# A change to a kernel

A Trainium2 kernel in raw Bass. Each change is traced through the code before it is run; then its result is given, and at the end why.

## The inputs

From the reference program:

~~~python
D_MODEL = 1024
BATCH = 1
SEQ = 512
DEPTH = 2
DEC_BATCH = 1
DEC_SEQ = 32
PAST_LEN = 256
CHUNK = 64
Q_BLOCK = 128
EPS = 1e-6
ROPE_BASE = 10000.0
F32 = jnp.float32
N_AB = DEPTH // 2
N_CD = DEPTH // 2
RET_HEADS = 4
RET_DK = 64
RET_DV = 128
SB_HEADS = 8
SB_DH = 64
BAND_HEADS = 8
BAND_DH = 64
BAND_CHUNKS = 8
BAND_WINDOW = BAND_CHUNKS * CHUNK
REL_CLIP = 128
SSD_HEADS = 8
SSD_P = 64
SSD_GROUPS = 2
SSD_N = 128
SSD_CONV = 4
SSD_INNER = SSD_HEADS * SSD_P
SSD_CONV_DIM = SSD_INNER + 2 * SSD_GROUPS * SSD_N
D_FF = 2816
RET_QK_W = RET_HEADS * RET_DK
RET_V_W = RET_HEADS * RET_DV
SB_W = SB_HEADS * SB_DH
BAND_W = BAND_HEADS * BAND_DH
AB_IN = 2 * RET_QK_W + 2 * RET_V_W + 3 * SB_W
AB_OUT = RET_V_W + SB_W
CD_IN = 3 * BAND_W + SSD_INNER + SSD_CONV_DIM + SSD_HEADS
CD_OUT = BAND_W + SSD_INNER
kernel_name = 'hybrid_streaming_encoder_step'
~~~

The reference program's inputs, by name, type and shape:

~~~text
x_prompt: float32 [1, 512, 1024]
x_sample: float32 [1, 32, 1024]
state_ret: float32 [1, 1, 4, 64, 128]
cache_sb_k: float32 [1, 1, 256, 8, 64]
cache_sb_v: float32 [1, 1, 256, 8, 64]
cache_band_k: float32 [1, 1, 256, 8, 64]
cache_band_v: float32 [1, 1, 256, 8, 64]
state_ssm: float32 [1, 1, 8, 64, 128]
state_conv: float32 [1, 1, 3, 1024]
norm_g: float32 [2, 3, 1024]
ffn_w_in: float32 [2, 2, 1024, 5632]
ffn_w_out: float32 [2, 2, 2816, 1024]
final_g: float32 [1024]
w_in_ab: float32 [1, 1024, 3072]
ret_gain: float32 [1, 512]
w_out_ab: float32 [1, 1024, 1024]
w_in_cd: float32 [1, 1024, 3080]
rel_bias: float32 [1, 8, 257]
conv_w: float32 [1, 4, 1024]
conv_b: float32 [1, 1024]
dt_bias: float32 [1, 8]
a_log: float32 [1, 8]
d_skip: float32 [1, 8]
ssd_gain: float32 [1, 512]
w_out_cd: float32 [1, 1024, 1024]
~~~

## The kernel

This version passes the check below. Parts that the changes do not touch are left out, as marked.

~~~python
from contextlib import ExitStack
import numpy as np
import concourse.bass as bass
from concourse import mybir
ALU = mybir.AluOpType
ACT = mybir.ActivationFunctionType
AXX = mybir.AxisListType.X
F32 = mybir.dt.float32
F32R = mybir.dt.float32r
P = 128
LP, LS = 512, 32
T = LP + LS
HT = T // 2
D = 1024
DC = D // P
# ... lines 16 to 18 left out
GC = FC // G
# ... lines 20 to 24 left out
SSD_H, SSD_P, SSD_G, SSD_N = 8, 64, 2, 128
TAPS = 4
TILES = LP // P
NORMS = 7
# ... lines 29 to 31 left out
C_ID, C_ONE, C_LE, C_GT, C_STRICT, C_NEGT, C_NEG1, C_ROT, C_MASKNEG, C_KDEC, C_QDEC = (
# ... lines 33 to 36 left out
P_NORM, P_FINAL, P_RET, P_SSD, P_CW, P_CB, P_DTB, P_ALOG, P_DSKIP, P_EPS = (
    0, 48, 56, 60, 64, 96, 104, 105, 106, 114)
NPAR = 116
# ... lines 40 to 59 left out
        half = slice(64 * (h % 2), 64 * (h % 2) + 64)
# ... lines 61 to 73 left out
def trunk(nc, ins, outs, ret_cdec):
    with ExitStack() as ctx:
        at = [(nc.sbuf_base + 63) // 64 * 64]
        def place(name, shape, dt, offset):
            return nc.alloc_sbuf_tensor_at(name, [P] + shape, dt, offset=offset)
# ... lines 79 to 86 left out
        a_at = at[0]
# ... lines 88 to 90 left out
        wraw = sb("wraw", [2, 2 * GC * P])
        const = sb("const", [NCONST])
        par = sb("par", [NPAR])
# ... lines 94 to 97 left out
        rstd = sb("rstd", [T])
# ... lines 99 to 102 left out
        tg = sb("tg", [2, T])
# ... lines 104 to 107 left out
        SC = DC * 0 + 2 * T * 4
# ... lines 109 to 135 left out
        dtn = place("dtn", [5, 40], F32, free_at + 27648)
# ... lines 137 to 139 left out
        zs = place("zs", [4, T], F32, a_at + 4 * SC)
        xs_n = place("xs_n", [5, 512], F32, a_at + 4 * SC + 8704)
        b_n = place("b_n", [5, 256], F32, a_at + 4 * SC + 18944)
        xpad = place("xpad", [2, 550], F32, a_at + 4 * SC + 24064)
        cacc = place("cacc", [547], F32, a_at)
# ... lines 145 to 150 stand in the diff
        ea = place("ea", [1], F32, ssum_at + 6400)
        seg = place("seg", [SSD_H, P], F32, tg_at)
        xd = place("xd", [512], F32, a_at)
        xw = place("xw", [512], F32, a_at + 2048)
        yn = place("yn", [512], F32, a_at + 4096)
# ... lines 156 to 167 left out
        ps = ctx.enter_context(nc.psum_tensor("ps", [P, 8, 512], F32))
        psf = ps[:].rearrange("p b n -> p (b n)")
        def bank(b, lo=0, hi=512, r0=0, r1=P):
            return ps[r0:r1, b, lo:hi]
        def pair(b):
            return ps[:, b:b + 2, 0:HT]
        def halves(ap):
            return ap.rearrange("p (a b) -> p a b", a=2)
        def sem(name):
            return ctx.enter_context(nc.semaphore(name))
        def C(at_, n=P, r0=0, r1=P):
            return const[r0:r1, at_:at_ + n]
        x_loaded = [sem(f"x_loaded{m}") for m in range(DC)]
        par_loaded, const_loaded, tab_loaded = sem("par_loaded"), sem("const_loaded"), sem("tab_loaded")
        cache_loaded, bt_loaded, cdc_loaded = sem("cache_loaded"), sem("bt_loaded"), sem("cdc_loaded")
        raw_loaded = [sem("raw_loaded0"), sem("raw_loaded1")]
        w_high = sem("w_high")
        w_split = [sem("w_split0"), sem("w_split1")]
        prod_done = [sem("prod_done0"), sem("prod_done1")]
        evac = [sem("evac0"), sem("evac1")]
        u_high, u_ready = sem("u_high"), sem("u_ready")
        first_loaded, ones_ready, ss_part = sem("first_loaded"), sem("ones_ready"), sem("ss_part")
        sq_done, ss_added, ss_total, rms_root, rstd_ready = (
            sem("sq_done"), sem("ss_added"), sem("ss_total"), sem("rms_root"), sem("rstd_ready"))
        sil_done, glu_done, act_high, act_ready = (
            sem("sil_done"), sem("glu_done"), sem("act_high"), sem("act_ready"))
        out_done = sem("out_done")
        y_ready = sem("y_ready")
        dve_step, act_step, pool_step = sem("dve_step"), sem("act_step"), sem("pool_step")
        conv_src, tp_done, tp_free = sem("conv_src"), sem("tp_done"), sem("tp_free")
        rot_src, rot_done, rot_free, rg_ready = sem("rot_src"), sem("rot_done"), sem("rot_free"), sem("rg_ready")
        rs_done, rs_att, ro_done, ro_evac, ro_sq, ro_ss, ro_root, ret_mix, cr_ready = (
            sem("rs_done"), sem("rs_att"), sem("ro_done"), sem("ro_evac"), sem("ro_sq"), sem("ro_ss"),
            sem("ro_root"), sem("ret_mix"), sem("cr_ready"))
        kt_done, kd_ready, st_done, st_ready = sem("kt_done"), sem("kd_ready"), sem("st_done"), sem("st_ready")
        qs_ready, skv_out = sem("qs_ready"), [sem("skv_out0"), sem("skv_out1")]
        rqk_ready, half_done, half_free = sem("rqk_ready"), sem("half_done"), sem("half_free")
        z_done, sb_ln, sb_sp, sb_high, cum_done, sb_w, so_done, so_mix = (
            sem("z_done"), sem("sb_ln"), sem("sb_sp"), sem("sb_high"), sem("cum_done"), sem("sb_w"),
            sem("so_done"), sem("so_mix"))
# ... lines 208 to 214 stand in the diff
        s_scaled, sst_ready, sst_loaded, yss_done, y_root, ssd_mix = (
            sem("s_scaled"), sem("sst_ready"), sem("sst_loaded"), sem("yss_done"), sem("y_root"), sem("ssd_mix"))
        bq_ready = sem("bq_ready")
        bs_done, b_max, b_exp, b_norm, bp_done, bp_copied, bo_done, band_mix, bt_masked = (
            sem("bs_done"), sem("b_max"), sem("b_exp"), sem("b_norm"), sem("bp_done"), sem("bp_copied"),
            sem("bo_done"), sem("band_mix"), sem("bt_masked"))
        y_sq, conv_left = sem("y_sq"), sem("conv_left")
        stages = []
        for f in range(2):
            stages += [(ins["wf_in"][f, 0], GC, DC), (ins["wf_out"][f, 0], DC // 2, GC),
                       (ins["wf_in"][f, 1], GC, DC), (ins["wf_out"][f, 1], DC // 2, GC)]
            if f == 0:
                stages += [(ins["w_ab"], 12, DC), (ins["w_abo"][0], DC // 2, DC // 2),
                           (ins["w_abo"][1], DC // 2, DC // 2)]
        for f in range(2, 4):
# ... lines 230 to 246 stand in the diff
        SECOND_AT = [6, 10, 15]
        FIRST_OUT = [p_ - 4 + sum(q < p_ for q in SECOND_AT) for p_ in range(BAND_N)]
        CD_CHUNKS = 12
        HALVES_AB, HALVES_CD = 10 + DC, 10 + DC + CD_CHUNKS
# ... lines 251 to 257 stand in the diff
                        body(2 * i + j, (first + j) % 2, i, j)
            if count % 2:
                body(count - 1, (first + count - 1) % 2, count // 2, 0)
        ctx.enter_context(nc.allow_non_contiguous_dma(reason="small tables"))
        block = ctx.enter_context(nc.Block())
# ... lines 263 to 272 stand in the diff
                if n == 0:
                    sp.dma_start(wraw[:, 0, 0:K * P], arr[0][:, 0:K * P]).then_inc(first_loaded, 16)
                    for m in range(1, DC, 2):
                        sp.dma_start(x[:, m, :], ins["x"][m]).then_inc(x_loaded[m], 16)
                    sp.dma_start(wraw[:, 0, K * P:2 * K * P], arr[0][:, K * P:2 * K * P]).then_inc(raw_loaded[0], 16)
                    sp.wait_ge(x_loaded[DC - 1], 16)
                    load(1, 1)
                    with sp.Fori(1, count // 2) as it:
# ... lines 281 to 292 stand in the diff
        def _(pool):
# ... lines 294 to 306 stand in the diff
                            pool.wait_ge(prod_done[s], (c0, c1)[s] + i)
                        pool.reg_add(high, high, 1)
                        raw = wraw[:, par_, s * K * P:(s + 1) * K * P]
                        nc.gpsimd.tensor_scalar(wh[:, s, 0:K * P], raw, 1.0, 1.0, ALU.mult,
                                                ALU.mult).then_inc(w_high, 1)
                        pool.wait_ge(w_high, pool.snap(high))
                        nc.gpsimd.tensor_tensor(wl[:, s, 0:K * P], raw, wh[:, s, 0:K * P].bitcast(F32),
                                                ALU.subtract).then_inc(w_split[s], 1)
# ... lines 315 to 324 left out
        def _(pe):
            def product(s, c, K, act_t, ready, base, k0=0, mixes=None, b0=0):
                pe.wait_ge(w_split[s], c + 1)
                if not isinstance(c, int) or c:
                    pe.wait_ge(evac[s], c)
                for k in range(K):
                    if ready is not None:
                        pe.wait_ge(ready, mixes[k] if mixes else base + k + 1)
                    for w, parts in ((wh, (0, 1)), (wl, (0,))):
                        for part in parts:
                            for half in range(2):
                                last = nc.tensor.matmul(
                                    bank(b0 + 2 * s + half, 0, HT), w[:, s, k * P:(k + 1) * P],
                                    act_t[:, k0 + k, part, half * HT:(half + 1) * HT],
                                    start=(k == 0 and w is wh and part == 0), stop=(k == K - 1 and w is wl))
                last.then_inc(prod_done[s], 1)
            def half_product(s, c, K, act_t, half, b):
                if half == 0:
                    pe.wait_ge(w_split[s], c + 1)
# ... lines 344 to 351 left out
            def sum_squares(n):
# ... lines 353 to 356 left out
                for half in range(2):
                    last = nc.tensor.matmul(bank(4 + half, 0, HT), C(C_ONE), ssum[:, half * HT:(half + 1) * HT],
# ... lines 359 to 365 stand in the diff
                    product(1, c1 + lo, K, act_t, ready, base)
                    if body:
                        body(0)
                    return
                with pe.Fori(lo, hi) as i:
                    product(0, c0 + i, K, act_t, ready, base)
                    product(1, c1 + i, K, act_t, ready, base)
# ... lines 373 to 384 stand in the diff
                    pe.wait_ge(u_ready, k + 1)
                    for w, parts in ((wh, (0, 1)), (wl, (0,))):
# ... lines 387 to 398 left out
                    last.then_inc(ss_part if k < K - 1 else ss_total, 1)
                product(1, c1, K, u, None, 0)
            def ffn(f, n):
                st = FFN_STAGE[f]
# ... lines 403 to 409 left out
                run(st + 3, a, act_ready, FC * f + GC)
            def turn_chunk(src, c, source, value):
                pe.wait_ge(source, value)
                pe.wait_ge(tp_free, c)
                for t in range(TILES):
# ... lines 415 to 421 stand in the diff
                pe.wait_ge(rot_src, c + 1)
# ... lines 423 to 609 left out
            def stick_out(p_, before):
# ... lines 611 to 614 left out
                else:
                    pe.wait_ge(evac[1], c1 + 12)
# ... lines 617 to 625 left out
            def stick_out_sample(p_, before):
# ... lines 627 to 629 left out
                for c in range(4):
                    for kt in range(3):
                        n = P if kt < 2 else LS
                        for hh in (2 * c, 2 * c + 1):
# ... lines 634 to 636 left out
                            last = nc.tensor.matmul(bank(6, c * LS, (c + 1) * LS, b, b + 64), v,
# ... lines 638 to 644 stand in the diff
                if half:
                    pe.wait_ge(half_free, len(chunks) + m + 1)
                elif m == 0:
                    pe.wait_ge(half_free, len(chunks))
                    pe.wait_ge(ret_mix, 4)
                else:
                    q = m - 1
                    pe.wait_ge(evac[q % 2], (r0, r1)[q % 2] + q // 2 + 1)
# ... lines 653 to 698 left out
            for p_ in range(2, LAST):
# ... lines 700 to 709 left out
                elif p_ == 7:
                    stick_out(6, 3)
            ret_product(14)
            stick_cum(LAST)
# ... lines 714 to 749 stand in the diff
                s, p_ = chunks[m]
                if n == 0:
                    pe.wait_ge(evac[0], c0 + 4)
                elif n == 2:
# ... lines 754 to 756 left out
                elif m:
                    s_, q_ = chunks[m - 1]
                    pe.wait_ge(evac[s_], (c0, c1)[s_] + q_ + 1)
# ... lines 760 to 783 left out
            def ssd_states(t):
                n = P if t < TILES else LS
# ... lines 786 to 791 stand in the diff
                    pe.wait_ge(sst_ready, 2 * t)
# ... lines 793 to 826 left out
            def band_s(n):
# ... lines 828 to 835 left out
                if t < TILES:
                    w = (t + 1) * P
                    for e in range(2):
                        r = slice(64 * e, 64 * e + 64)
# ... lines 840 to 846 stand in the diff
                            nc.tensor.matmul(bank(B + g, 0, PAST, 64 * i, 64 * i + 64), bqz[:, 2 * g + i, :, :],
# ... lines 848 to 872 left out
            def band_out(n):
# ... lines 874 to 885 left out
                else:
                    for cc in range(4):
                        for j in range(3):
                            m = P if j < 2 else LS
                            for e in range(2):
# ... lines 891 to 893 left out
                                last = nc.tensor.matmul(bank(1, cc * LS, (cc + 1) * LS, b, b + 64), v,
# ... lines 895 to 901 stand in the diff
                if half:
                    pe.wait_ge(half_free, HALVES_CD + m + 1)
                elif m == 0:
                    pe.wait_ge(evac[1], c1 + 10)
                    pe.wait_ge(ssd_mix, 4)
                else:
                    pe.wait_ge(evac[(m - 1) % 2], (o0, o1)[(m - 1) % 2] + (m - 1) // 2 + 1)
# ... lines 909 to 913 left out
            pe.wait_ge(evac[1], c1 + 4)
            pe.wait_ge(dtn_ready, 1)
# ... lines 916 to 935 left out
            for n in range(BAND_N):
# ... lines 937 to 942 left out
                    band_s(n + 2)
# ... lines 944 to 950 stand in the diff
            ffn(3, 5)
            sum_squares(6)
        @block.scalar
        def _(act):
# ... lines 955 to 959 left out
            act.dma_start(par[:], ins["par"]).then_inc(par_loaded, 16)
            for m in range(0, DC, 2):
                act.dma_start(x[:, m, :], ins["x"][m]).then_inc(x_loaded[m], 16)
            def square(n, m, wait_x):
                wait_x()
                if n == 0:
                    if m >= 2:
                        act.wait_ge(ss_part, m - 1)
                else:
                    act.wait_ge(ss_added, (DC - 1) * (n - 1) + (max(m - 2, 1) if m >= 2 else 0))
                nc.scalar.activation(sq[:, m % 2, :], x[:, m, :], ACT.Square).then_inc(sq_done, 1)
            def root(n):
                act.wait_ge(ss_total, n + 1)
                if n:
                    act.wait_ge(rstd_ready, n)
# ... lines 975 to 987 stand in the diff
                squares_after(FFN_STAGE[f] + 3, n + 1)
            turned = [0]
            def take_turned(dst, lo):
                act.wait_ge(tp_done, turned[0] + 1)
                nc.scalar.copy(dst[:, 0:TILES, lo:lo + P], bank(6).rearrange("p (t c) -> p t c", t=TILES))
                nc.scalar.copy(dst[0:LS, 4, lo:lo + P], bank(7, 0, P, 0, LS)).then_inc(tp_free, 1)
                turned[0] += 1
            for m in range(DC):
                square(0, m, lambda: act.wait_ge(x_loaded[m], 16))
            act.dma_start(const[:], ins["const"]).then_inc(const_loaded, 16)
            act.dma_start(tab[:], ins["tab"]).then_inc(tab_loaded, 16)
# ... lines 999 to 1001 left out
            act.dma_start(s0[:], ins["s_ret"]).then_inc(cache_loaded, 16)
            for c in range(4):
                take_turned(rv_n, c * P)
            for c in range(4):
# ... lines 1006 to 1012 stand in the diff
                nc.scalar.activation(rg[:, c, :], tg[:, s, :], ACT.Silu).then_inc(rg_ready, 1)
# ... lines 1014 to 1017 left out
            def ret_root(h):
                act.wait_ge(ro_ss, h + 2)
                nc.scalar.activation(rsq[:, h, 0:LP], bank(4), ACT.Sqrt,
                                     bias=par[:, P_EPS:P_EPS + 1], scale=1.0 / RET_DV).then_inc(ro_root, 1)
# ... lines 1022 to 1026 left out
            nc.scalar.activation(rsq[:, :, LP:T], bank(5, 0, P).rearrange("p (h q) -> p h q", h=RET_H), ACT.Sqrt,
                                 bias=par[:, P_EPS:P_EPS + 1], scale=1.0 / RET_DV).then_inc(ro_root, 1)
# ... lines 1029 to 1072 left out
            for p_ in range(LAST + 1):
# ... lines 1074 to 1076 left out
                if p_ == 0:
                    act.wait_ge(prod_done[1], c1 + 12)
                    act.dma_start(kc_t[:], ins["kc"]).then_inc(cache_loaded, 16)
                    act.dma_start(vc_n[:], ins["vc"]).then_inc(cache_loaded, 16)
# ... lines 1081 to 1083 left out
            squares_after(AB_OUT, 2)
            act.wait_ge(out_done, 16 * 6)
            ffn(1, 2)
            act.dma_start(bt[:], ins["bias"]).then_inc(bt_loaded, 16)
# ... lines 1088 to 1093 stand in the diff
                take_turned(bv_n, c * P)
            nc.scalar.activation(ea[0:8, :], par[0:8, P_ALOG:P_ALOG + 1], ACT.Exp).then_inc(a_neg, 1)
            act.wait_ge(dt_evac, 1)
            link(nc.scalar.activation(dtl[0:8, :], dtr[0:8, :], ACT.Abs))
            link(nc.scalar.activation(dtl[0:8, :], dtl[0:8, :], ACT.Exp, scale=-1.0))
            nc.scalar.activation(dtl[0:8, :], dtl[0:8, :], ACT.Ln, bias=par[0:8, P_EPS + 1:P_EPS + 2]).then_inc(dt_ln, 1)
            for c in range(8):
                s = c % 2
                act.wait_ge(conv_acc, c + 1)
                if c < 6:
                    act.wait_ge(tp_done, 12 + c - 1 if c >= 2 else 12)
# ... lines 1105 to 1120 stand in the diff
            def ssd_exps(t):
                n = P if t < TILES else LS
# ... lines 1123 to 1145 left out
            nc.scalar.activation(halves(rms[:]), pair(6), ACT.Sqrt, bias=par[:, P_EPS:P_EPS + 1],
                                 scale=1.0 / (SSD_H * SSD_P)).then_inc(y_root, 1)
# ... lines 1148 to 1196 left out
        def _(dve):
# ... lines 1198 to 1203 left out
            def split(dst_hi, dst_lo, src, hi_sem, hi_count, out_sem):
                V.tensor_scalar(dst_hi, src, 1.0, None, ALU.mult).then_inc(hi_sem, 1)
                dve.wait_ge(hi_sem, hi_count)
# ... lines 1207 to 1213 stand in the diff
            def add_squares(n, m):
                dve.wait_ge(sq_done, DC * n + m + 1)
                if m == 1:
                    if n:
                        dve.wait_ge(ss_total, n)
                    V.tensor_tensor(ssum[:], sq[:, 0, :], sq[:, 1, :], ALU.add).then_inc(ss_added, 1)
                elif m:
                    dve.wait_ge(ss_added, (DC - 1) * (n - 1) + m - 1)
                    V.tensor_tensor(ssum[:], ssum[:], sq[:, m % 2, :], ALU.add).then_inc(ss_added, 1)
            def inv_rms(n):
                dve.wait_ge(rms_root, n + 1)
# ... lines 1225 to 1231 stand in the diff
                    V.scalar_tensor_tensor(halves(x[:, m, :]), pair(b0 + 2 * s), factor, halves(x[:, m, :]), ALU.mult,
# ... lines 1233 to 1242 stand in the diff
                dve.wait_ge(prod_done[s], count)
                src = ps[0:rows, 2 * s:2 * s + 2, 0:HT]
                if factor is None:
                    V.tensor_tensor(halves(dst), src, halves(rstd[0:rows, :]), ALU.mult).then_inc(evac[s], 1)
                else:
                    V.scalar_tensor_tensor(halves(dst), src, factor, halves(rstd[0:rows, :]), ALU.mult,
                                           ALU.mult).then_inc(evac[s], 1)
            def ffn(f, n):
# ... lines 1251 to 1257 stand in the diff
                        scaled(1, c1 + i + 1, tg[:, 1, :])
                        dve.wait_ge(evac[1], c1 + i + 1)
                        dve.wait_ge(sil_done, done + i + 1)
                        V.tensor_tensor(tg[:, 1, :], tg[:, 1, :], sil[:], ALU.mult).then_inc(glu_done, 1)
# ... lines 1262 to 1266 left out
                    residual(st + 1, 0.5, n + 1 if g == 1 else None)
            V.memset(ones[:], 1.0).then_inc(ones_ready, 1)
            dve.wait_ge(par_loaded, 16)
            for m in range(DC):
# ... lines 1271 to 1277 stand in the diff
                for c in range(chunks):
                    s = c % 2
# ... lines 1280 to 1292 left out
            for c in range(4):
                s = c % 2
                scaled(s, count(4 + c // 2, s), tg[:, s, :])
                dve.wait_ge(evac[s], count(4 + c // 2, s))
                V.tensor_tensor(rqk[:, c, :], tg[:, s, :], tab[:, A_COS:A_COS + T], ALU.mult).then_inc(rot_src, 1)
# ... lines 1298 to 1406 left out
            def stick_mix_sample():
                dve.wait_ge(so_done, 3)
                src = bank(6, 0, P).rearrange("p (c q) -> p c q", c=4)
# ... lines 1410 to 1416 stand in the diff
                cols_ = slice(half * HT, (half + 1) * HT)
                if half:
                    dve.wait_ge(prod_done[s], (r0, r1)[s] + m // 2 + 1)
                else:
                    dve.wait_ge(half_done, len(chunks) + m + 1)
                V.scalar_tensor_tensor(x[:, m, cols_], bank(7, 0, HT), 1.0, x[:, m, cols_], ALU.mult,
                                       ALU.add).then_inc(evac[s] if half else half_free, 1)
# ... lines 1424 to 1504 left out
            residual(AB_OUT, 1.0, 2)
            ffn(1, 2)
# ... lines 1507 to 1526 stand in the diff
                X = xpad[:, s, :]
                dve.wait_ge(prod_done[s], count(p_, s))
                V.tensor_copy(X[:, 515:518], cs[:, c, :])
                V.tensor_tensor(X[:, 3:3 + HT], bank(2 * s, 0, HT), rstd[:, 0:HT], ALU.mult)
                V.tensor_tensor(X[:, 3 + HT:3 + LP], bank(2 * s + 1, 0, LP - HT), rstd[:, HT:LP], ALU.mult)
                V.tensor_tensor(X[:, 518:550], bank(2 * s + 1, LP - HT, HT), rstd[:, LP:T],
                                ALU.mult).then_inc(evac[s], 1)
                dve.wait_ge(evac[s], count(p_, s))
# ... lines 1535 to 1537 left out
                if c >= 1:
                    if c <= 6:
                        dve.wait_ge(conv_src, c)
                    else:
                        dve.wait_ge(conv_out, c - 4)
                link(V.tensor_scalar(cacc[:], X[:, 0:547], w[0], par[:, P_CB + c:P_CB + c + 1], ALU.mult, ALU.add))
                for i in range(1, TAPS):
                    last = V.scalar_tensor_tensor(cacc[:], X[:, i:i + 547], w[i], cacc[:], ALU.mult, ALU.add)
# ... lines 1546 to 1551 stand in the diff
                    dve.wait_ge(a_neg, 1)
                    V.tensor_scalar(dtda[32:40, :], dtda[0:8, :], ea[0:8, :], -1.0, ALU.mult,
                                    ALU.mult).then_inc(dt_ready, 1)
            chunks = [(s, p_) for p_ in range(4, 10) for s in range(2)]
            def part_evac(n):
# ... lines 1557 to 1560 left out
                if half:
                    dve.wait_ge(prod_done[s], count(p_, s))
                else:
                    dve.wait_ge(half_done, HALVES_AB + m + 1)
                V.scalar_tensor_tensor(dst, bank(4 if n == 1 else 0, 0, HT),
                                       DH ** -0.5 if m >= 4 and m % 2 == 0 else 1.0, rstd[:, cols_],
                                       ALU.mult, ALU.mult).then_inc(evac[s] if half else half_free, 1)
# ... lines 1568 to 1598 left out
            def ssd_sum(t):
# ... lines 1600 to 1607 left out
                V.tensor_tensor(yn[0:n, :], bank(5, 0, 512, 0, n), yn[0:n, :], ALU.add).then_inc(y_sum, 1)
# ... lines 1609 to 1612 left out
                V.tensor_tensor(S, bank(6), S, ALU.add).then_inc(sst_ready, 1)
                dve.wait_ge(sst_ready, 2 * t + 2)
            def ssd_gate(t):
                n = P if t < TILES else LS
                dve.wait_ge(yt_done, t + 1)
# ... lines 1618 to 1626 stand in the diff
            dve.wait_ge(conv_out, 4)
# ... lines 1628 to 1633 left out
            for t in range(TILES):
# ... lines 1635 to 1640 stand in the diff
                if t + 2 <= TILES:
# ... lines 1642 to 1650 stand in the diff
            ssd_sum(TILES)
            part_evac(17)
            ssd_gate(TILES)
# ... lines 1654 to 1657 left out
            def ssd_scale(c):
                link(V.scalar_tensor_tensor(zs[:, c, :], zs[:, c, :], par[:, P_SSD + c:P_SSD + c + 1], rms[:],
                                            ALU.mult, ALU.mult))
# ... lines 1661 to 1667 stand in the diff
                cols_ = slice(half * HT, (half + 1) * HT)
                if half:
                    dve.wait_ge(prod_done[s], (o0, o1)[s] + m // 2 + 1)
                else:
                    dve.wait_ge(half_done, HALVES_CD + m + 1)
                V.scalar_tensor_tensor(x[:, m, cols_], bank(0, 0, HT), 1.0, x[:, m, cols_], ALU.mult,
                                       ALU.add).then_inc(evac[s] if half else half_free, 1)
            def band_max(n):
# ... lines 1676 to 1683 left out
                for e in range(2):
                    bias = bt[:, 2 * c + e, (3 - t) * P:512] if t < TILES else bsm[:, e, :]
                    V.tensor_tensor_reduce(pr[n % 2][:, e, 0:w], bank(B + e, 0, w), bias, -1.0, 3e38,
                                           ALU.add, ALU.min, bst[:, n % 2, 0, e:e + 1]).then_inc(b_max, 1)
# ... lines 1688 to 1713 left out
            for n in range(BAND_N):
# ... lines 1715 to 1718 left out
                else:
# ... lines 1720 to 1726 stand in the diff
                if n == 4:
# ... lines 1728 to 1742 left out
def kernel(x_prompt, x_sample, state_ret, cache_sb_k, cache_sb_v, cache_band_k, cache_band_v,
# ... lines 1744 to 1755 left out
    par = np.zeros((P, NPAR), np.float32)
# ... lines 1757 to 1772 left out
                                 for g in range(G)]) for i in range(4)])
# ... lines 1774 to 1781 stand in the diff
    def vals(v):
        return np.ascontiguousarray(f(v)[0, 0].reshape(2, P, 512).transpose(1, 0, 2))
    ext = np.pad(f(rel_bias)[0][:, 1:257], ((0, 0), (0, 383)), mode="edge")
    idx = np.arange(P)[:, None] - np.arange(512)[None, :] + 511
    arrays = {
        "x": np.ascontiguousarray(xcat.T).reshape(DC, P, T),
        "const": const, "tab": tab, "par": par,
        "wf_in": wf_in, "wf_out": wf_out,
        "w_ab": pairs_of(f(w_in_ab)[0], ab, DC),
        "w_abo": np.stack([pairs_of(f(w_out_ab)[0][512 * i:512 * i + 512], list(range(DC)), DC // 2)
# ... lines 1792 to 1798 stand in the diff
        "s_ssm": np.ascontiguousarray(f(state_ssm)[0, 0].transpose(2, 0, 1)).reshape(P, 512),
        "conv": np.ascontiguousarray(f(state_conv)[0, 0].reshape(3, DC, P).transpose(2, 1, 0)),
        "bias_s": np.ascontiguousarray(ext[:, idx[0:LS, P:P + PAST + LS]].reshape(2, P, PAST + LS).transpose(1, 0, 2)),
        "bias": np.ascontiguousarray(ext[:, idx].transpose(1, 0, 2)),
# ... lines 1803 to 1808 left out
    ins = {k: nc.dram_tensor("in_" + k, v.shape, F32, kind="ExternalInput").ap() for k, v in arrays.items()}
# ... lines 1810 to 1814 left out
    rows = {k: o[k].reshape(512, T).T for k in ("sk", "sv", "bk", "bv")}
# ... lines 1816 to 1828 left out
~~~

## The check

Each version is built for the chip and then run in the instruction-level simulator with its race detector on. The run must end, and the outputs must be finite and agree with the reference within bounds. A version can fail by a data race, a semaphore race, a deadlock, NaN or inf, wrong values, a read of memory that it has not written, or a refusal by the build. The simulator fills memory that was never written with NaN and refuses most reads of bytes that still belong to an earlier tile.

## Change 1, to the kernel above

~~~diff
--- before.py
+++ after.py
@@ -145,6 +145,8 @@
         dtda = place("dtda", [T], F32, a_at + SC)
         dtl = place("dtl", [T], F32, a_at + SC + 2176)
         dtr = place("dtr", [T], F32, sil_at)
+        dtw = place("dtw", [DC * 32 + SSD_H], F32, a_at + 4 * SC)
+        dtp = place("dtp", [T], F32, a_at + 4 * SC + 1088)
         hl = place("hl", [SSD_H, P], F32, ssum_at)
         cbm = place("cbm", [SSD_G, P], F32, ssum_at + 4096)
         eg = place("eg", [2, 24], F32, ssum_at + 5120)
@@ -208,7 +210,8 @@
         conv_acc, conv_out, dt_evac, dt_ln, dt_ready, dtn_done, dtn_ready, a_neg = (
             sem("conv_acc"), sem("conv_out"), sem("dt_evac"), sem("dt_ln"), sem("dt_ready"), sem("dtn_done"),
             sem("dtn_ready"), sem("a_neg"))
-        z_silu = sem("z_silu")
+        z_silu, dtw_ready, dt_part, dt_scaled, dt_sum = (
+            sem("z_silu"), sem("dtw_ready"), sem("dt_part"), sem("dt_scaled"), sem("dt_sum"))
         g_done, g_exp, cb_done, hl_ready, seg_done, seg_exp, m_ready, xw_ready, y_done, y_sum, yt_done, yz_done = (
             sem("g_done"), sem("g_exp"), sem("cb_done"), sem("hl_ready"), sem("seg_done"), sem("seg_exp"),
             sem("m_ready"), sem("xw_ready"), sem("y_done"), sem("y_sum"), sem("yt_done"), sem("yz_done"))
@@ -230,17 +233,15 @@
             stages += [(ins["wf_in"][f, 0], GC, DC), (ins["wf_out"][f, 0], DC // 2, GC),
                        (ins["wf_in"][f, 1], GC, DC), (ins["wf_out"][f, 1], DC // 2, GC)]
             if f == 2:
-                stages += [(ins["w_bv"], 2, DC), (ins["w_dt"], 1, DC), (ins["w_cd"], 10, DC),
+                stages += [(ins["w_bv"], 2, DC), (ins["w_cd"], 10, DC),
                            (ins["w_cdo"][0], DC // 2, DC // 2), (ins["w_cdo"][1], DC // 2, DC // 2)]
         STAGE = {}
-        pairs, slot = 0, [0, 0]
+        pairs = 0
         for n, (arr, count, K) in enumerate(stages):
-            lone = arr is ins["w_dt"]
-            STAGE[n] = (pairs, slot[0], slot[1], count, K, lone)
+            STAGE[n] = (pairs, pairs, pairs, count, K)
             pairs += count
-            slot = [slot[0] + count, slot[1] + (0 if lone else count)]
-        FFN_STAGE = [0, 7, 11, 20]
-        AB_IN, AB_RET, AB_OUT, CD_V, CD_DT, CD_IN, CD_SSD, CD_OUT = 4, 5, 6, 15, 16, 17, 18, 19
+        FFN_STAGE = [0, 7, 11, 19]
+        AB_IN, AB_RET, AB_OUT, CD_V, CD_IN, CD_SSD, CD_OUT = 4, 5, 6, 15, 16, 17, 18
         BAND = [(c, t) for c in range(3) for t in range(TILES)] + [(3, TILES)] + [(3, t) for t in range(TILES)]
         BAND_N = len(BAND)
         IN_AT = {0: 20, 1: 21, 2: 22, 3: 23}
@@ -251,7 +252,7 @@
         HEADS = list(range(4)) + [SB_H] + list(range(4, SB_H))
         LAST = SB_H
         def pairs_loop(eng, n, body):
-            first, _, _, count, _, _ = STAGE[n]
+            first, _, _, count, _ = STAGE[n]
             if count >= 2:
                 with eng.Fori(0, count // 2) as i:
                     for j in range(2):
@@ -263,10 +264,9 @@
         @block.sync
         def _(sp):
             for n, (arr, count, K) in enumerate(stages):
-                first, c0, c1, _, _, lone = STAGE[n]
-                width = (1 if lone else 2) * K * P
+                first, c0, c1, _, _ = STAGE[n]
                 def load(i, par_, *_):
-                    sp.dma_start(wraw[:, par_, 0:width], arr[i]).then_inc(raw_loaded[par_], 16)
+                    sp.dma_start(wraw[:, par_, 0:2 * K * P], arr[i]).then_inc(raw_loaded[par_], 16)
                 def load_after(i, par_, *_):
                     sp.wait_ge(w_split[1], c1 + i - 1)
                     load(i, par_)
@@ -281,12 +281,6 @@
                         for j in range(2):
                             load_after(2 * it + j, j)
                     load_after(count - 1, (count - 1) % 2)
-                elif n == CD_IN:
-                    for i in range(count):
-                        if i == 1:
-                            sp.wait_ge(w_split[0], c0)
-                        sp.wait_ge(w_split[1], c1 + max(i - 1, 0))
-                        load(i, (first + i) % 2)
                 else:
                     pairs_loop(sp, n, load_after)
         @block.gpsimd
@@ -294,13 +288,12 @@
             high = ctx.enter_context(pool.register("highs"))
             pool.reg_mov(high, 0)
             for n, (arr, count, K) in enumerate(stages):
-                first, c0, c1, _, _, lone = STAGE[n]
-                per = 1 if lone else 2
+                first, c0, c1, _, _ = STAGE[n]
                 def split(i, par_, it, j):
                     start = n == 0 and isinstance(i, int) and i == 0
                     if not start:
                         pool.wait_ge(raw_loaded[par_], 16 * ((first + j) // 2 + 1 + it))
-                    for s in range(per):
+                    for s in range(2):
                         if start:
                             pool.wait_ge((first_loaded, raw_loaded[0])[s], 16)
                         if not isinstance(i, int) or (c0, c1)[s] + i:
@@ -359,7 +352,7 @@
                                             start=True, stop=True)
                 last.then_inc(ss_total, 1)
             def run(stage, act_t, ready, base, lo=0, hi=None, body=None):
-                _, c0, c1, count, K, _ = STAGE[stage]
+                _, c0, c1, count, K = STAGE[stage]
                 hi = count if hi is None else hi
                 if hi - lo == 1:
                     product(0, c0 + lo, K, act_t, ready, base)
@@ -373,12 +366,12 @@
                     if body:
                         body(i - lo)
             def first_pair(stage, n):
-                _, c0, c1, _, K, _ = STAGE[stage]
+                _, c0, c1, _, K = STAGE[stage]
                 product(0, c0, K, u, u_ready, DC * n)
                 sum_squares(n)
                 product(1, c1, K, u, u_ready, DC * n)
             def opening():
-                _, c0, c1, _, K, _ = STAGE[0]
+                _, c0, c1, _, K = STAGE[0]
                 pe.wait_ge(w_split[0], 1)
                 pe.wait_ge(ones_ready, 1)
                 for k in range(K):
@@ -415,7 +408,7 @@
                     nc.tensor.transpose(bank(6, t * P, (t + 1) * P), src[:, t * P:(t + 1) * P], C(C_ID))
                 nc.tensor.transpose(bank(7, 0, P, 0, LS), src[:, LP:T], C(C_ID)).then_inc(tp_done, 1)
             ffn(0, 0)
-            _, c0, c1, count, _, _ = STAGE[AB_IN]
+            _, c0, c1, count, _ = STAGE[AB_IN]
             def turn_value(s, pair_, c):
                 turn_chunk(tg[:, s, :], c, evac[s], (c0, c1)[s] + pair_ + 1)
             def rotate(c):
@@ -638,7 +631,7 @@
                                                     W[0:n, at_:at_ + LS], start=(kt == 0), stop=(kt == 2),
                                                     skip_group_check=True)
                 last.then_inc(so_done, 1)
-            _, r0, r1, _, KR, _ = STAGE[AB_RET]
+            _, r0, r1, _, KR = STAGE[AB_RET]
             def ret_product(j):
                 m, half = j // 2, j % 2
                 s, c = m % 2, (r0, r1)[m % 2] + m // 2
@@ -714,36 +707,47 @@
             ret_product(15)
             stick_out(LAST, 4)
             pe.wait_ge(sb_w, LAST + 1)
-            _, c0, c1, count, K, _ = STAGE[AB_OUT]
+            _, c0, c1, count, K = STAGE[AB_OUT]
             for i in range(count):
                 for s in range(2):
                     product(s, (c0, c1)[s] + i, K, a, so_mix, 0, 4, [3, 3, 4, 5])
             ffn(1, 2)
             ffn(2, 3)
             first_pair(CD_V, 4)
-            _, c0, c1, _, _, _ = STAGE[CD_V]
+            _, c0, c1, _, _ = STAGE[CD_V]
             turn_value(0, 0, 8)
             product(0, c0 + 1, DC, u, None, 0)
             turn_value(1, 0, 9)
             product(1, c1 + 1, DC, u, None, 0)
             turn_value(0, 1, 10)
-            product(0, STAGE[CD_DT][1], DC, u, None, 0)
+            pe.wait_ge(dtw_ready, 1)
+            for half in range(2):
+                for k in range(DC):
+                    g = 32 * (k % 4)
+                    last = nc.tensor.matmul(bank(4 + half, 0, HT, g, g + 32), dtw[:, k * 32:(k + 1) * 32],
+                                            x[:, k, half * HT:(half + 1) * HT], start=(k < 4), stop=(k >= 4))
+            last.then_inc(dt_part, 1)
+            _, c0, c1, _, _ = STAGE[CD_IN]
+            def turn_conv(c):
+                turn_chunk(tg[:, c % 2, :], 12 + c, conv_src, c + 1)
+            product(0, c0, DC, u, None, 0)
             turn_value(1, 1, 11)
-            _, c0, c1, _, _, _ = STAGE[CD_IN]
-            def turn_conv(s, c):
-                turn_chunk(tg[:, s, :], 12 + c, conv_src, c + 1)
-            product(0, c0, DC, u, None, 0)
+            pe.wait_ge(dt_scaled, 1)
+            for half in range(2):
+                last = nc.tensor.matmul(bank(4 + half, 0, HT, 0, SSD_H), dtw[:, DC * 32:DC * 32 + SSD_H],
+                                        dtp[:, half * HT:(half + 1) * HT], start=True, stop=True)
+            last.then_inc(dt_sum, 1)
             for c in range(1, 8):
                 product(c % 2, (c0, c1)[c % 2] + c // 2, DC, u, None, 0)
-                if c < 7:
-                    turn_conv((c - 1) % 2, c - 1)
-            pe.wait_ge(dt_ready, 1)
-            pe.wait_ge(tp_free, 18)
-            for t in range(5):
-                n = P if t < TILES else LS
-                last = nc.tensor.transpose(bank(6, 40 * t, 40 * t + 40, 0, n), dtda[0:40, t * P:t * P + n],
-                                           C(C_ID, 40, 0, 40))
-            last.then_inc(dtn_done, 1)
+                if c >= 2:
+                    turn_conv(c - 2)
+                if c == 6:
+                    pe.wait_ge(dt_ready, 1)
+                    for t in range(5):
+                        n = P if t < TILES else LS
+                        last = nc.tensor.transpose(bank(5, 40 * t, 40 * t + 40, 0, n), dtda[0:40, t * P:t * P + n],
+                                                   C(C_ID, 40, 0, 40))
+                    last.then_inc(dtn_done, 1)
             chunks = [(s, p_) for p_ in range(4, 10) for s in range(2)]
             def part(n):
                 m, half = n // 2, n % 2
@@ -786,6 +790,7 @@
                 r = slice(t * P, t * P + n)
                 if t == 0:
                     pe.wait_ge(evac[0], c0 + 5)
+                    pe.wait_ge(tp_free, 18)
                 if t in (0, TILES):
                     pe.wait_ge(sst_loaded, 17)
                 if t:
@@ -840,7 +845,7 @@
                         last = nc.tensor.matmul(bank(B + e, 0, w), bq_t[r, c, t * P:(t + 1) * P], bk_t[r, c, 0:w],
                                                 start=True, stop=True)
                 else:
-                    pe.wait_ge(cdc_loaded, 64)
+                    pe.wait_ge(cdc_loaded, 80)
                     pe.wait_ge(bq_ready, 1)
                     for g in range(2):
                         for i in range(2):
@@ -895,7 +900,7 @@
                                                         pt[0:m, h // 4, at_:at_ + LS], start=(j == 0), stop=(j == 2),
                                                         skip_group_check=True)
                 last.then_inc(bo_done, 1)
-            _, o0, o1, _, KO, _ = STAGE[CD_SSD]
+            _, o0, o1, _, KO = STAGE[CD_SSD]
             def ssd_product(j):
                 m, half = j // 2, j % 2
                 s, c = m % 2, (o0, o1)[m % 2] + m // 2
@@ -944,7 +949,7 @@
                 band_out(n)
                 if n in SECOND_AT:
                     ssd_product(FIRST_OUT[n] + 1)
-            _, c0, c1, count, K, _ = STAGE[CD_OUT]
+            _, c0, c1, count, K = STAGE[CD_OUT]
             for i in range(count):
                 for s in range(2):
                     product(s, (c0, c1)[s] + i, K, a, band_mix, 0, 4, [4, 4, 4, 5], 2)
@@ -975,13 +980,17 @@
                 nc.scalar.activation(halves(rms[:]), pair(4), ACT.Sqrt, bias=par[:, P_EPS:P_EPS + 1],
                                      scale=1.0 / D).then_inc(rms_root, 1)
             def squares_after(stage, n):
-                _, c0, c1, _, _, _ = STAGE[stage]
+                _, c0, c1, _, _ = STAGE[stage]
                 for m in range(DC):
-                    square(n, m, lambda: act.wait_ge(evac[m % 2], (c0, c1)[m % 2] + m // 2 + 1))
+                    act.wait_ge(evac[m % 2], (c0, c1)[m % 2] + m // 2 + 1)
+                    if n < NORMS - 1:
+                        nc.scalar.activation(u[:, m, 0, :], x[:, m, :], ACT.Identity,
+                                             scale=par[:, P_NORM + 8 * n + m:P_NORM + 8 * n + m + 1]).then_inc(u_high, 1)
+                    square(n, m, lambda: None)
             def ffn(f, n):
                 root(n)
                 for g in range(G):
-                    _, c0, _, _, _, _ = STAGE[FFN_STAGE[f] + 2 * g]
+                    _, c0, _, _, _ = STAGE[FFN_STAGE[f] + 2 * g]
                     with act.Fori(0, GC) as i:
                         act.wait_ge(evac[0], c0 + i + 1)
                         nc.scalar.activation(sil[:], tg[:, 0, :], ACT.Silu).then_inc(sil_done, 1)
@@ -1006,7 +1015,7 @@
                 act.wait_ge(evac[c % 2], STAGE[AB_IN][1 + c % 2] + 2 + c // 2 + 1)
                 act.dma_start(outs["sv"][c], tg[:, c % 2, :]).then_inc(skv_out[c % 2], 16)
                 take_turned(sv_n, c * P)
-            _, c0, c1, _, _, _ = STAGE[AB_IN]
+            _, c0, c1, _, _ = STAGE[AB_IN]
             for c in range(4):
                 p_, s = 6 + c // 2, c % 2
                 act.wait_ge(evac[s], (c0, c1)[s] + p_ + 1)
@@ -1088,6 +1097,7 @@
             ffn(2, 3)
             root(4)
             act.dma_start(cs[:], ins["conv"]).then_inc(cdc_loaded, 16)
+            act.dma_start(dtw[:], ins["w_dt"]).then_inc(cdc_loaded, 16)
             for c in range(4):
                 act.wait_ge(evac[c % 2], STAGE[CD_V][1 + c % 2] + c // 2 + 1)
                 act.dma_start(outs["bv"][c], tg[:, c % 2, :]).then_inc(skv_out[c % 2], 16)
@@ -1105,16 +1115,17 @@
                     dst = tg[:, s, :]
                     nc.scalar.activation(dst[:, 0:LP], cacc[:, 0:LP], ACT.Silu)
                     nc.scalar.activation(dst[:, LP:T], cacc[:, LP + 3:LP + 3 + LS], ACT.Silu).then_inc(conv_src, 1)
-                    take_turned(xs_n if c < 4 else b_n, (c % 4) * P)
                     if c >= 4:
                         nc.scalar.copy(bc_t[:, c - 4, :], dst).then_inc(conv_out, 1)
                 else:
                     dst = bc_t[:, c - 4, :]
                     nc.scalar.activation(dst[:, 0:LP], cacc[:, 0:LP], ACT.Silu)
                     nc.scalar.activation(dst[:, LP:T], cacc[:, LP + 3:LP + 3 + LS], ACT.Silu).then_inc(conv_out, 1)
+                if 1 <= c < 7:
+                    take_turned(xs_n if c < 5 else b_n, ((c - 1) % 4) * P)
             act.dma_start(outs["conv"], cnew[:]).then_inc(conv_left, 16)
             act.dma_start(sst[:, 1, :], ins["s_ssm"]).then_inc(sst_loaded, 16)
-            _, c0, c1, _, _, _ = STAGE[CD_IN]
+            _, c0, c1, _, _ = STAGE[CD_IN]
             def gate_silu(c):
                 act.wait_ge(evac[c % 2], (c0, c1)[c % 2] + 4 + c // 2 + 1)
                 nc.scalar.activation(zs[:, c, :], zs[:, c, :], ACT.Silu).then_inc(z_silu, 1)
@@ -1207,7 +1218,8 @@
                 V.tensor_tensor(dst_lo, src, dst_hi.bitcast(F32), ALU.subtract).then_inc(out_sem, 1)
             def norm_chunk(n, m):
                 g = par[:, P_NORM + 8 * n + m:P_NORM + 8 * n + m + 1]
-                V.tensor_scalar(u[:, m, 0, :], x[:, m, :], g, None, ALU.mult).then_inc(u_high, 1)
+                if n == 0:
+                    V.tensor_scalar(u[:, m, 0, :], x[:, m, :], g, None, ALU.mult).then_inc(u_high, 1)
                 dve.wait_ge(u_high, DC * n + m + 1)
                 V.scalar_tensor_tensor(u[:, m, 1, :], x[:, m, :], g, u[:, m, 0, :].bitcast(F32), ALU.mult,
                                        ALU.subtract).then_inc(u_ready, 1)
@@ -1225,7 +1237,7 @@
                 V.reciprocal(rstd[:], rms[:]).then_inc(rstd_ready, 1)
                 dve.wait_ge(rstd_ready, n + 1)
             def residual(stage, factor, n=None, b0=0):
-                _, c0, c1, _, _, _ = STAGE[stage]
+                _, c0, c1, _, _ = STAGE[stage]
                 for m in range(DC):
                     s, c = m % 2, (c0, c1)[m % 2] + m // 2 + 1
                     dve.wait_ge(prod_done[s], c)
@@ -1233,10 +1245,10 @@
                                            ALU.add).then_inc(evac[s], 1)
                     if n is not None:
                         dve.wait_ge(evac[s], c)
+                        if m:
+                            add_squares(n, m - 1)
                         if n < NORMS - 1:
                             norm_chunk(n, m)
-                        if m:
-                            add_squares(n, m - 1)
                 if n is not None:
                     add_squares(n, DC - 1)
             def scaled(s, count, dst, factor=None, rows=P):
@@ -1251,7 +1263,7 @@
                 inv_rms(n)
                 for g in range(G):
                     st = FFN_STAGE[f] + 2 * g
-                    _, c0, c1, _, _, _ = STAGE[st]
+                    _, c0, c1, _, _ = STAGE[st]
                     done = FC * f + GC * g
                     with dve.Fori(0, GC) as i:
                         scaled(0, c0 + i + 1, tg[:, 0, :])
@@ -1271,7 +1283,7 @@
                 dve.wait_ge(x_loaded[m], 16)
                 norm_chunk(0, m)
             ffn(0, 0)
-            _, c0, c1, _, _, _ = STAGE[AB_IN]
+            _, c0, c1, _, _ = STAGE[AB_IN]
             def count(p_, s):
                 return (c0, c1)[s] + p_ + 1
             def values(p0, chunks, turned0, leave0):
@@ -1410,7 +1422,7 @@
                 link(V.tensor_scalar(a[:, 4:8, 0, LP:T], src, 1.0, None, ALU.mult))
                 V.tensor_tensor(a[:, 4:8, 1, LP:T], src, a[:, 4:8, 0, LP:T].bitcast(F32),
                                 ALU.subtract).then_inc(so_mix, 1)
-            _, r0, r1, _, _, _ = STAGE[AB_RET]
+            _, r0, r1, _, _ = STAGE[AB_RET]
             def ret_add(j):
                 m, half = j // 2, j % 2
                 s = m % 2
@@ -1507,20 +1519,21 @@
             dve.wait_ge(bt_loaded, 16)
             V.memset(bt[0:64, :, 448:512], NEG).then_inc(bt_masked, 1)
             ffn(2, 3)
-            _, c0, c1, _, _, _ = STAGE[CD_V]
+            _, c0, c1, _, _ = STAGE[CD_V]
             inv_rms(4)
+            dve.wait_ge(cdc_loaded, 32)
+            dtw3 = dtw[:, 0:DC * 32].rearrange("p (k h) -> p k h", k=DC)
+            V.tensor_tensor(dtw3, dtw3, par[:, P_NORM + 8 * 4:P_NORM + 8 * 5].unsqueeze(2).broadcast_to([P, DC, 32]),
+                            ALU.mult).then_inc(dtw_ready, 1)
             values(0, 4, 8, 2)
-            cdt = STAGE[CD_DT][1] + 1
-            dve.wait_ge(cdc_loaded, 16)
-            scaled(0, cdt, dtr[0:8, :], rows=8)
-            dve.wait_ge(evac[0], cdt)
-            V.tensor_scalar(dtr[0:8, :], dtr[0:8, :], par[0:8, P_DTB:P_DTB + 1], None, ALU.add).then_inc(dt_evac, 1)
+            dve.wait_ge(dt_part, 1)
+            V.tensor_tensor(halves(dtp[:]), pair(4), halves(rstd[:]), ALU.mult).then_inc(dt_scaled, 1)
             V.memset(xpad[:, :, 0:3], 0.0)
             link(V.memset(dtda[:], 0.0))
             for s in range(2):
                 dve.wait_ge(skv_out[s], 16 * 4)
             dve.wait_ge(tp_done, 12)
-            _, c0, c1, _, _, _ = STAGE[CD_IN]
+            _, c0, c1, _, _ = STAGE[CD_IN]
             for c in range(8):
                 s = c % 2
                 p_ = c // 2
@@ -1546,6 +1559,14 @@
                     if i < TAPS - 1:
                         link(last)
                 last.then_inc(conv_acc, 1)
+                if c == 0:
+                    dve.wait_ge(dt_sum, 1)
+                    V.tensor_scalar(halves(dtr[0:SSD_H, :]), ps[0:SSD_H, 4:6, 0:HT], par[0:8, P_DTB:P_DTB + 1], None,
+                                    ALU.add).then_inc(dt_evac, 1)
+                if c == 6:
+                    dve.wait_ge(dtn_done, 1)
+                    V.tensor_copy(dtn[:, 0:TILES, :], bank(5, 0, 160).rearrange("p (t c) -> p t c", t=TILES))
+                    V.tensor_copy(dtn[0:LS, 4, :], bank(5, 160, 200, 0, LS)).then_inc(dtn_ready, 1)
                 if c == 2:
                     dve.wait_ge(dt_ln, 1)
                     link(V.scalar_tensor_tensor(dtda[0:8, :], dtr[0:8, :], 0.0, dtl[0:8, :], ALU.max, ALU.add))
@@ -1618,9 +1639,6 @@
                 V.tensor_tensor(zs[:, :, t * P:t * P + n], bank(7).rearrange("p (c r) -> p c r", c=4)[:, :, 0:n],
                                 zs[:, :, t * P:t * P + n], ALU.mult).then_inc(yz_done, 1)
             part_evac(0)
-            dve.wait_ge(dtn_done, 1)
-            V.tensor_copy(dtn[:, 0:TILES, :], bank(6, 0, 160).rearrange("p (t c) -> p t c", t=TILES))
-            V.tensor_copy(dtn[0:LS, 4, :], bank(6, 160, 200, 0, LS)).then_inc(dtn_ready, 1)
             dve.wait_ge(dtn_ready, 1)
             ssd_gates(0)
             part_evac(1)
@@ -1635,6 +1653,9 @@
                 part_evac(3 * t + 4)
                 ssd_sum(t)
                 part_evac(3 * t + 5)
+                if t == 1:
+                    dve.wait_ge(z_silu, 4)
+                    ssd_gate(0)
                 ssd_inputs(t + 1)
                 part_evac(3 * t + 6)
                 ssd_matrix(t + 1)
@@ -1642,9 +1663,6 @@
                     ssd_gates(t + 2)
                 if t == 0:
                     link(V.memset(bqz[:], 0.0))
-                if t == 1:
-                    dve.wait_ge(z_silu, 4)
-                    ssd_gate(0)
                 if t:
                     ssd_gate(t)
             part_evac(16)
@@ -1661,7 +1679,7 @@
                 link(V.tensor_scalar(a[:, c, 0, :], zs[:, c, :], 1.0, None, ALU.mult))
                 V.tensor_tensor(a[:, c, 1, :], zs[:, c, :], a[:, c, 0, :].bitcast(F32),
                                 ALU.subtract).then_inc(ssd_mix, 1)
-            _, o0, o1, _, _, _ = STAGE[CD_SSD]
+            _, o0, o1, _, _ = STAGE[CD_SSD]
             def ssd_add(j):
                 m, half = j // 2, j % 2
                 s = m % 2
@@ -1720,7 +1738,7 @@
                     ssd_add(FIRST_OUT[n])
                 if n + 2 < BAND_N:
                     if BAND[n + 2][1] == TILES:
-                        dve.wait_ge(cdc_loaded, 64)
+                        dve.wait_ge(cdc_loaded, 80)
                     band_max(n + 2)
                 if n < 4:
                     ssd_scale(n)
@@ -1774,8 +1792,9 @@
     ab = [4, 5, 6, 7, 20, 21, 22, 23, 0, 1, 2, 3, 8, 9, 10, 11] + list(range(12, 20))
     cd = list(range(16, 24)) + list(range(12, 16)) + [0, 4, 1, 5, 2, 6, 3, 7]
     wcd = f(w_in_cd)[0]
-    w_dt = np.zeros((D, P), np.float32)
-    w_dt[:, 0:SSD_H] = wcd[:, 24 * P:]
+    w_dt = np.zeros((P, DC * 32 + SSD_H), np.float32)
+    w_dt[:, 0:DC * 32].reshape(P, DC, 32)[:, :, 0:SSD_H] = wcd[:, 24 * P:].reshape(DC, P, SSD_H).transpose(1, 0, 2)
+    w_dt[:, DC * 32:] = np.arange(P)[:, None] % 32 == np.arange(SSD_H)[None]
     wcdo = f(w_out_cd)[0].reshape(2, 512, D)[::-1]
     def keys_t(v):
         return np.ascontiguousarray(f(v)[0, 0].reshape(PAST, 4, P).transpose(2, 1, 0))
@@ -1792,7 +1811,7 @@
                            for i in range(2)]),
         "w_bv": pairs_of(wcd[:, :24 * P], [8, 9, 10, 11], DC),
         "w_cd": pairs_of(wcd[:, :24 * P], cd, DC),
-        "w_dt": np.ascontiguousarray(w_dt.reshape(DC, P, P).transpose(1, 0, 2)).reshape(1, P, DC * P),
+        "w_dt": w_dt,
         "w_cdo": np.stack([pairs_of(wcdo[i], list(range(DC)), DC // 2) for i in range(2)]),
         "kc": keys_t(cache_sb_k), "vc": vals(cache_sb_v), "kb": keys_t(cache_band_k), "vb": vals(cache_band_v),
         "s_ret": np.ascontiguousarray(f(state_ret)[0, 0].reshape(2, P, P).transpose(1, 0, 2)),
~~~

### Trace

1. Hunks in order.
- Placements: `dtw` ([264] fp32, 1056 B) at a_at+4*SC, and `dtp` ([544], 2176 B) at +1088. New semaphores are dtw_ready, dt_part, dt_scaled and dt_sum.
- Stages: `w_dt` leaves the weight stream, STAGE has five fields, and the sync and gpsimd special cases go.
- PE: dt partial products in banks 4 and 5, a selection matmul, `turn_conv(c - 2)` one trip later, dtn transposes in bank 5, a tp_free 18 wait moved to ssd_states, and cdc_loaded 80.
- ACT: `u[:, m, 0, :]` is written in squares_after, dtw is loaded by DMA, and `take_turned` moves behind the `bc_t` copy and lags one chunk.
- DVE: norm_chunk writes high parts only for n == 0, add_squares comes earlier, dtw is scaled, dtp, dtr and dtn evacuations move, and `ssd_gate(0)` moves.
- Host: w_dt is repacked as [128, 264].

2. Stage numbers. After `w_bv` at 15 come `w_cd` 16, the two `w_cdo` 17 and 18, and the next ffn at 19. This matches `FFN_STAGE = [0, 7, 11, 19]` and the constants. Every pair now feeds both slots, so c0 = c1 = pairs. The raw wait `16 * ((first + j) // 2 + 1 + it)` counts one load per pair. The removed lone waits served only the lone load, and `load_after` still waits `w_split[1] >= c1 + i - 1`. Consistent.

3. Does the dtw DMA overwrite `a` while PE reads it? ACT issues it after `root(4)`, which waits ss_total 5. PE gives that in `first_pair(CD_V, 4)`, behind all of ffn(2,3). Matmuls complete in program order, so `a` is finished with. dtw ends at +1056, dtp spans +1088 to +3264, and xs_n starts at +8704. The alias is zs, whose printed evacuations come with the parts after the c loop. DVE passes `dve.wait_ge(dt_sum, 1)` at c == 0, after the last PE read of both. Closed.

4. cdc_loaded: `dve.wait_ge(cdc_loaded, 32)` needs cs and dtw both full, 16 each. The total goes from 64 to 80. The issue places of the other three loads are left out, so nothing is concluded from them.

5. The dt arithmetic. The gains are `par[:, 32:40]`, norm 4, broadcast over 32 columns. For k = 0..3, quadrants 0, 32, 64 and 96 get start; k = 4..7 accumulate into the same quadrants. The Trainium skill's PSUM page makes the zero region a bank by the quadrants written, so the four groups do not clear each other. All 128 rows of banks 4 and 5 are written before `pair(4)` is read. The selector `p % 32 == h` sums the four partials, and the zero columns stay finite. Bias is added after rstd, as before. Many other interleaved groups carry skip_group_check and these do not; the printed lines do not say what is checked there, so this is a residual risk only.

6. Banks 4 and 5. ACT's read in root(4) precedes rms_root 5, then inv_rms(4), then dtw_ready, then PE's write. The DVE read precedes dt_scaled, then the selection matmul. The dtr read precedes dt_evac, ACT's Ln, dt_ln and dt_ready, which PE awaits before the dtn transposes in bank 5. DVE's dtn copies follow dtn_done, and PE later waits dtn_ready. Closed by these waits.

7. Could the delayed turns deadlock? At c = 0, DVE gives conv_acc 1, then waits dt_sum, which PE issues before its c loop. Then dt_evac releases ACT. At c = 1, ACT gives conv_src 2 and take_turned waits tp_done 13. PE gives that after product c = 2, which needs evac[0] >= c0+1, supplied by DVE c = 0. At c = 4, ACT waits tp_done 15, given at PE's c = 4, where turn_conv(2) needs conv_src 3 and tp_free 14. At ACT c = 6, take needs tp_done 18: PE turns chunk 5 at c = 7, with evac[1] >= c1+3 from DVE c = 5. DVE's `dtn_done` at c = 6 needs dt_ready from c = 2. No cycle. Destinations are right too: c = 1..4 fill xs_n at 0..384, and c = 5, 6 fill b_n at 0 and 128.

8. New neighbours on ACT for c = 4 and c = 5. The old order was
`nc.scalar.activation(dst[:, LP:T], ...).then_inc(conv_src, 1)`,
`take_turned(...)`,
`nc.scalar.copy(bc_t[:, c - 4, :], dst).then_inc(conv_out, 1)`.
The old take_turned waited tp_done 12+c+1; PE raised it only after `pe.wait_ge(source, value)` with conv_src >= c+1. So the old copy was ordered behind completion of both Silu writes.

9. Does another wait now stand there? At c = 4, dst = tg[:, 0, :]. ACT waits conv_acc 5 and tp_done 15, writes columns 0:512, writes 512:544 with conv_src to 5, then at once runs the copy reading all 544 columns. The new take_turned is below the copy, and even its tp_done 16 concerns chunk 3 only. Neither ACT nor anything else waits conv_src 5 before that read. Chunk 5 repeats this with tg[:, 1, :].

10. Is queue order enough? The ScalarE queue is FIFO in issue, but the Trainium skill's VectorE page reports that a same-engine read-after-write without a semaphore reads stale data, naming a ScalarE accumulator output used as the next op's scale among the cases. The kernel itself acts on that: the dtl chain on ACT wraps Abs and Exp in `link(...)`, and DVE waits evac before rereading X. The copy therefore has an unordered read of bytes that the preceding activations write, present on every schedule.

11. ACT's u write: it comes after evac of chunk m, which follows prod_done of products behind the old u reads on PE. DVE waits `u_high >= DC*n+m+1` before using it. ACT reads x with a [P,1] scale, which is legal. For n = 1 the count continues from DVE's 8. The earlier add_squares(m-1) needs sq_done m, which ACT gives without waiting for norm_chunk. Closed.

12. ssd_gate(0) now precedes ssd_inputs(2). It waits z_silu 4 and yt_done 1. The PE and ACT producer order is partly left out, so no fault is asserted.

13. Weighing. The only fault that follows from printed lines is the ACT copy of tg right behind the two Silu writes at c = 4, its semaphore chain having left with take_turned. Values may well come out right in simulation, but the race detector should see the unordered pair. The missing skip_group_check and the moved gate are lesser, unproven risks. The forecast is a data race on tg.

Verdict before the run: it fails with a data race (chance of passing: 10 in 100).

### Result

The version deadlocked.

~~~text
DeadlockException: Deadlock detected!
simulate(): machine quiescent with 13 timeline(s) still parked — deadlock:
  Core 0: PE waits for DVE, DVE waits for PE.
  The program has branches, so an instruction said to be still to come may never run.
  Core 0: PE is stuck at I-6440 (EventSemaphore, just before kernel.py:408): evac1 (Sem122) is 112 and must be >= 114. DVE I-10808 (TensorTensor, kernel.py:1545) would add 1, but comes 15 instructions after I-10787, where DVE is stuck; 27 more instructions would add to it.
  Core 0: DVE is stuck at I-10787 (EventSemaphore, just before kernel.py:1542): tp_done (Sem143) is 11 and must be >= 12. PE I-6445 (Matm
~~~

## Trying a fix

PE waits for evac1 114 in `turn_chunk`; DVE waits for tp_done 12, which `turn_value(1, 1, 11)` must give. `turn_value` looks up `c1` when called. Thirty pairs per ffn and twenty for AB put CD_V at 110 and CD_IN at 112. The change moved `_, c0, c1, _, _ = STAGE[CD_IN]` above that call, so it asks for 112 + 2 instead of 110 + 2. DVE has given 112 and gives more only past its own wait. The message is cut after PE I-6445. A repair must rebind after the call; the earlier `product` can name the stage directly, keeping the new order. No other printed `turn_value` call follows a rebind. The unordered `bc_t` copy of step 9 would show next, so it gets a conv_src wait.

~~~diff
--- before.py
+++ after.py
@@ -728,9 +728,9 @@
                                             x[:, k, half * HT:(half + 1) * HT], start=(k < 4), stop=(k >= 4))
             last.then_inc(dt_part, 1)
-            _, c0, c1, _, _ = STAGE[CD_IN]
             def turn_conv(c):
                 turn_chunk(tg[:, c % 2, :], 12 + c, conv_src, c + 1)
-            product(0, c0, DC, u, None, 0)
+            product(0, STAGE[CD_IN][1], DC, u, None, 0)
             turn_value(1, 1, 11)
+            _, c0, c1, _, _ = STAGE[CD_IN]
             pe.wait_ge(dt_scaled, 1)
             for half in range(2):
@@ -1117,4 +1117,5 @@
                     nc.scalar.activation(dst[:, LP:T], cacc[:, LP + 3:LP + 3 + LS], ACT.Silu).then_inc(conv_src, 1)
                     if c >= 4:
+                        act.wait_ge(conv_src, c + 1)
                         nc.scalar.copy(bc_t[:, c - 4, :], dst).then_inc(conv_out, 1)
                 else:
~~~

With `c1` still 110, the turn waits for evac1 112, already reached; tp_done becomes 12 and DVE enters its conv loop, whose waits form no cycle. The added ACT wait counts increments that ACT itself has issued, so it cannot block. What remains open lies in left-out lines: the use of banks 6 and 7 before the moved tp_free 18 wait, and the moved `ssd_gate(0)`. Either could show a race or another deadlock, so the odds are moderately good. Chance of passing: 72 in 100.

The patched version passed the check.

The run confirms that rebinding after the call ends the deadlock (patched version not run on a chip). It is a cure and gives up nothing of the change; passing the wait value into `turn_value` would also do, so "A repair must rebind after the call" is too strong. That the `bc_t` race "would show next" is unproven: no run tested either hunk alone. "No other printed `turn_value` call follows a rebind" is false: `turn_value(0, 0, 8)` follows `STAGE[CD_V]`, the binding it needs.

## Why change 1 failed

A Python closure reads its enclosing variables when it is called, so a wait value follows the last rebinding that ran before the call. The rule is the language's, and the code's own stage counts bear it out. Before the change, `turn_value(1, 1, 11)` stood above the rebinding to `STAGE[CD_IN]`, which protected it. The waits are in the program itself, so a chip would hang too (not run).

The trace in hindsight. Step 7 went wrong. It asked "Could the delayed turns deadlock?" but began at "At c = 0, DVE gives conv_acc 1", assuming DVE had passed `dve.wait_ge(tp_done, 12)` and PE had finished `turn_value(1, 1, 11)`. No step worked out that call's wait. Quoting `evac[s], (c0, c1)[s] + pair_ + 1` beside the rebinding just above the call would have shown a wait for evacuations that DVE's unstarted loop had to supply. "No cycle" was false. Step 2 checked that the stage counts were consistent, but not which stage each closure reads.

Steps 8 to 10 named a second fault: the `bc_t` copy read `tg` with no wait on the Silu writes, once `take_turned` had moved below it. The message does not reach it. The patched version adds `act.wait_ge(conv_src, c + 1)` before the copy and so lacks it; its pass does not prove the finding, since the version with only the deadlock removed was not run. Step 13 called this race "the only fault that follows from printed lines". That was false: the deadlock follows from printed lines too, and it comes earlier.

To carry over. When a change moves a helper's call, or a reassignment of variables that the helper's closure reads, so that their order changes, work out the helper's wait value at the new call site and compare it with what the other engine can have signalled by then.
